# A change to a kernel

A Trainium2 kernel in raw Bass. Each change is traced through the code before it is run; then its result is given, and at the end why.

## The inputs

From the reference program:

~~~python
D_MODEL = 1024
BATCH = 1
SEQ = 256
DEPTH = 1
HEAD_DIM = 64
N_Q_HEADS = 8
N_KV_HEADS = 2
Q_GROUP = N_Q_HEADS // N_KV_HEADS
Q_WIDTH = N_Q_HEADS * HEAD_DIM
KV_WIDTH = N_KV_HEADS * HEAD_DIM
AXIS_DIM = HEAD_DIM // 2
ROPE_THETA = 10000.0
Q_BLOCK = 128
GRID_W = 64
LRU_WIDTH = D_MODEL
LRU_BLOCKS = 16
LRU_BLOCK_W = LRU_WIDTH // LRU_BLOCKS
CONV_WIDTH = 4
CONV_PAD = (1, 2)
RG_C = 8.0
N_BRANCHES = 2
IN_WIDTH = Q_WIDTH + 2 * KV_WIDTH + 2 * LRU_WIDTH + N_BRANCHES * D_MODEL
SPLITS = (Q_WIDTH, Q_WIDTH + KV_WIDTH, Q_WIDTH + 2 * KV_WIDTH,
          Q_WIDTH + 2 * KV_WIDTH + LRU_WIDTH, Q_WIDTH + 2 * KV_WIDTH + 2 * LRU_WIDTH)
N_EXPERTS = 32
TOP_K = 4
D_FF = D_MODEL
SWIGLU_LIMIT = 7.0
SWIGLU_ALPHA = 1.702
DISPATCH_BLOCK = 256
NORM_EPS = 1e-6
kernel_name = 'hybrid_gqa_rglru_moe_encoder'
_drawn_inputs = setup_inputs
def setup_inputs(seed: int = 0) -> dict:
    key = jax.random.key(seed)
    ks = jax.random.split(key, 24)
    f32 = jnp.float32
    nrm = lambda k, shape, fan_in: jax.random.normal(k, shape, f32) * (fan_in ** -0.5)
    small = lambda k, shape: 0.01 * jax.random.normal(k, shape, f32)
    gain = lambda k, shape: 1.0 + 0.05 * jax.random.normal(k, shape, f32)
    u = jax.random.uniform(ks[13], (DEPTH, 2, LRU_WIDTH), f32, 0.9, 0.999)
    s = u ** (1.0 / RG_C)
    lru_lambda = jnp.log(s) - jnp.log1p(-s)
    return {
        'x': jax.random.normal(ks[0], (BATCH, SEQ, D_MODEL), f32),
        'norm1_g': gain(ks[1], (DEPTH, D_MODEL)),
        'w_in': nrm(ks[2], (DEPTH, D_MODEL, IN_WIDTH), D_MODEL),
        'b_in': small(ks[3], (DEPTH, IN_WIDTH)),
        'q_norm_g': gain(ks[4], (DEPTH, HEAD_DIM)),
        'k_norm_g': gain(ks[5], (DEPTH, HEAD_DIM)),
        'conv_w': nrm(ks[6], (DEPTH, CONV_WIDTH, LRU_WIDTH), CONV_WIDTH),
        'conv_b': small(ks[7], (DEPTH, LRU_WIDTH)),
        'lru_wa': nrm(ks[8], (DEPTH, 2, LRU_BLOCKS, LRU_BLOCK_W, LRU_BLOCK_W), LRU_BLOCK_W),
        'lru_ba': small(ks[9], (DEPTH, 2, LRU_BLOCKS, LRU_BLOCK_W)),
        'lru_wi': nrm(ks[10], (DEPTH, 2, LRU_BLOCKS, LRU_BLOCK_W, LRU_BLOCK_W), LRU_BLOCK_W),
        'lru_bi': small(ks[11], (DEPTH, 2, LRU_BLOCKS, LRU_BLOCK_W)),
        'lru_lambda': lru_lambda,
        'w_attn_o': nrm(ks[14], (DEPTH, Q_WIDTH, D_MODEL), Q_WIDTH),
        'w_lru_o': nrm(ks[15], (DEPTH, LRU_WIDTH, D_MODEL), LRU_WIDTH),
        'w_out': nrm(ks[16], (DEPTH, D_MODEL, D_MODEL), D_MODEL),
        'norm2_g': gain(ks[17], (DEPTH, D_MODEL)),
        'w_router': nrm(ks[18], (DEPTH, D_MODEL, N_EXPERTS), D_MODEL),
        'b_router': small(ks[19], (DEPTH, N_EXPERTS)),
        'w_gu': nrm(ks[20], (DEPTH, N_EXPERTS, D_MODEL, 2 * D_FF), D_MODEL),
        'b_gu': small(ks[21], (DEPTH, N_EXPERTS, 2 * D_FF)),
        'w_down': nrm(ks[22], (DEPTH, N_EXPERTS, D_FF, D_MODEL), D_FF),
        'b_down': small(ks[23], (DEPTH, N_EXPERTS, D_MODEL)),
        'final_g': gain(ks[12], (D_MODEL,)),
    }
def setup_inputs(seed=0):
    import zlib
    import numpy as np
    out = dict(_drawn_inputs(seed))
    spreads = {}
    factors = {'q_norm_g': 3.595,
     'k_norm_g': 3.316,
     'lru_ba': 22.193,
     'lru_bi': 13.862,
     'b_gu': 8.0,
     'b_down': 8.0}
    for name, (base, spread) in spreads.items():
        noise = np.random.default_rng([zlib.crc32(name.encode()), seed]).standard_normal(out[name].shape)
        drawn = base * np.exp(spread * noise) if base else spread * noise
        out[name] = __import__('jax').numpy.asarray(drawn.astype(out[name].dtype))
    for name, factor in factors.items():
        out[name] = (out[name] * factor).astype(out[name].dtype)
    return out
~~~

## The kernel

This version passes the check below. Parts that the changes do not touch are left out, as marked.

~~~python
import numpy as np
import concourse.bass as bass
from concourse import mybir
from contextlib import ExitStack
P = 128
D = 1024
TOK = 256
T = TOK // P
KD = D // P
HD = 64
NQ, NKV = 8, 2
NH = NQ + NKV
QW, KVW = NQ * HD, NKV * HD
QKV = QW + 2 * KVW
GRID_W = 64
# ... lines 16 to 19 left out
NE, TOPK = 32, 4
FF = 1024
LIMIT, ALPHA = 7.0, 1.702
BANK = 512
# ... lines 24 to 27 left out
UNROLL = 4
AHEAD = 2
CAP = 64
ROUNDS = TOK // CAP
# ... lines 32 to 36 left out
def encoder_layer(nc, x, consts, squares, rows, pre, w_lru, w_gu, w_down, b_down, out):
# ... lines 38 to 41 left out
    with ctx:
        def sb(name, shape, dt=f32):
            return ctx.enter_context(nc.sbuf_tensor(name, shape, dt))
        def sem(name):
            return ctx.enter_context(nc.semaphore(name))
# ... lines 47 to 112 left out
        pair_out = [lru[:, 5120:6144], lru[:, 6144:7168]]
        sel_next, sel_gate = by_t(lru[:, 7168:7296]), by_t(lru[:, 7296:7552])
        sgT = [by_t(lru[:, 7552:7808]), by_t(lru[:, 7808:8064])]
# ... lines 116 to 137 left out
        x2_cols = lambda t, h: x2[:, t, h * BANK:(h + 1) * BANK].rearrange("p (r q) -> p q r", r=4)
        bdn, gateT = pair_out[1][0:NE, :], sgT[1][0:NE, :, :]
        gv = gub.rearrange("p (j h n) -> p j h n", j=KD, h=2)
        as3 = lambda b: b.rearrange("p (j n) -> p j n", j=KD)
        ps = ctx.enter_context(nc.psum_tensor("ps", [P, 8, BANK], f32))
        def half(bank, h):
            return ps[:, bank, h * TOK:(h + 1) * TOK]
        cst_in, tables_in, sq_in, bias_in, late_in, out_done_dma = (
            sem(n) for n in ("cst_in", "tables_in", "sq_in", "bias_in", "late_in", "out_stored"))
        x_in = [sem(f"x_in{t}") for t in range(T)]
        ident_in, first_half = sem("ident_in"), sem("first_half_in")
        slot_full = [sem(f"slot_full{i}") for i in range(SLOTS)]
        extra_full = [sem(f"extra_full{i}") for i in range(2)]
        half_full = sem("half_full")
        router_in = sem("router_weights_in")
        lruw_in = sem("lru_weights_in")
        split_hi, split_lo = sem("chunk_high"), sem("chunk_low")
        h_hi, h_lo = sem("h_high"), sem("h_low")
        lru_free, rec_ok, rec_high, rec_low, attn_high, attn_low = (
            sem(n) for n in ("lru_scaled", "recurrent_ok", "recurrent_high", "recurrent_low", "attn_high", "attn_low"))
        chunk_used = [sem(f"chunk_used{j}") for j in range(PER)]
        gu_done, dn_done = chunk_used[3], chunk_used[5]
        v_step, a_step = sem("v_step"), sem("a_step")
        sq_sum, var_inv, rstd_ok, normed = sem("sq_sum"), sem("var_inv"), sem("rstd_ok"), sem("normed")
        tposed, hT_v = sem("tposed"), sem("hT_v")
        ones_ok, rstd_row, first_high = sem("ones_ok"), sem("rstd_row"), sem("first_h_high")
        group_done, group_read = sem("group_done"), sem("group_read")
        qkv_done, qkv_ok = sem("qkv_done"), sem("qkv_ok")
        conv_ok, conv_half = sem("conv_ok"), sem("conv_half")
        margins = sem("margins")
        gate_ps, gate_read, lru_x, lru_t, lru_w, lru_s, lru_unit = (
            sem(n) for n in ("lru_gate_ps", "lru_gate_read", "lru_exp", "lru_t", "lru_w", "lru_s", "lru_unit"))
        gelu_ok, xT_v, xT_a, wrg_ok, warm_ok = (
            sem(n) for n in ("gelu_ok", "x2T_v", "x2T_a", "router_weights_ok", "warm_ok"))
        tables_ok, scale_ok = sem("rope_tables_ok"), sem("q_scale_ok")
        lam_e, lam_ok, hb_ok = sem("lam_exp"), sem("lam_ok"), sem("half_bias_ok")
        qk_inv, qk_rs, rot_ok, qk_tp, qk_cp = sem("qk_inv"), sem("qk_rs"), sem("rot_ok"), sem("qk_tposed"), sem("qk_copied")
        score_ps, max_ok, exp_ok, prob_ok, pT_ps, pT_ok, pv_ps, attn_ok = (
            sem(n) for n in ("score_ps", "max_ok", "exp_ok", "prob_ok", "probT_ps", "probT_ok", "pv_ps", "attn_ok"))
        branch_ps, merged_ok, mixed_ps, x2_ok = sem("branch_ps"), sem("merged_ok"), sem("mixed"), sem("x2_ok")
        logit_ps, top_ok, ex_ok, mask_ok, rank_ps, gateT_ps, cols_ok, passes_ok, tri_ok = (
            sem(n) for n in ("logit_ps", "top_ok", "top_exp_ok", "mask_ok", "rank_ps", "gateT_ps",
                             "cols_ok", "passes_ok", "tri_ok"))
        sel_ok, xg_ps, xg_cp, xT_ps, xg_ok, gu_v, gu_a, tp_ps, tp_read, sgate_ok, sg_ps, sg_ok = (
            sem(n) for n in ("sel_ok", "xg_ps", "xg_copied", "xgT_ps", "xg_ok", "gu_copied_v", "gu_copied_a", "tp_ps",
                             "tp_read", "sel_gate_ok", "sgT_ps", "sgT_ok"))
        g_ok, sig_ok, u_ok, a1_ok, act_ok, out_ok, y_ok = (
            sem(n) for n in ("g_clamped", "sigmoid_ok", "u_clamped", "gated_ok", "act_ok", "out_ok", "y_ok"))
# ... lines 186 to 192 stand in the diff
        CHUNKS, UNIT = 8, CH // 2
        PLACE = [2 * (c % PAIRS) for c in range(CHUNKS)]
        UNITS = [(8, 0), (8, 1), (9, 0), (9, 1), (10, 0), (10, 1), (11, 0), (11, 1), (13, 0), (13, 1),
                 (12, 0), (12, 1), (14, 0), (14, 1)]
        UNIT_SLOT = [4, 5, 0, 1, 4, 5, 0, 1, LOWS, 4, 5, 0, 1, LOWS]
        UNIT_FREED = [(group_done, 16), (group_done, 16), (group_done, 20), (group_done, 20), (group_done, 26),
                      (group_done, 28), (group_done, 30), (group_done, 32), (gate_ps, 32), (branch_ps, 2),
                      (branch_ps, 3), (branch_ps, 4), (branch_ps, 6), (branch_ps, 7)]
        BR_UNIT, MIX_UNIT = 4, 10
        SLOT_ORDER = [2, 3, 4, 5, 0, 1, LOWS, SLOTS - 1]
        EARLIER = [PLACE.count(s) + UNIT_SLOT.count(s) for s in range(SLOTS - 1)] + [1]
        FREED = {2: (group_done, 24), 4: (branch_ps, KD), 5: (mixed_ps, 1), 0: (mixed_ps, 2), 1: (mixed_ps, 3),
                 LOWS: (mixed_ps, 4)}
        EXTRA = (42, 43)
        HALF = 41
        SP_UNROLL = 2 * UNROLL
        RING_CHUNKS = [k for k in range(PER * SP_UNROLL) if k not in EXTRA]
        SINGLES = len(RING_CHUNKS) - 2
        def chunk_no(n, j):
            return j if isinstance(n, int) and n == 0 else PER * n - 2 + j
        def step_of(k):
            return (0, k) if k < 4 else divmod(k + 2, PER)
        def extra_rows(x, r):
            return late[:, r * 2048:(r + 1) * 2048] if x == 0 else (pbuf, xr_flat)[r][:, 0:2048]
        def slot(s):
            return ring[s]
        CONSUMED = ([(group_done, 4), (group_done, 8), (qkv_done, T), (qkv_done, 2 * T)]
                    + [(group_done, 12)])
        IN_CHUNK, Q_CHUNK = [0, 1, 4, 5, 6, 7], 2
        CAST_V, UNIT_CAST_V = (5,), (2, 3)
        SCORES_AT, VALUES_FROM, VALUES_AT = (16, 19, 22, 25), (19, 22, 25, 28), (21, 23, 26, 29)
        def casts_before(c):
            return 2 * sum(b not in CAST_V for b in range(c))
        WIDTH = [KD * 2 * KVW if c == Q_CHUNK + 1 else CH for c in range(CHUNKS)]
        def low(c):
            return ring_r[PLACE[c]][:, 0:WIDTH[c]]
        def high(c):
            return ring_r[PLACE[c] + 1][:, 0:WIDTH[c]]
# ... lines 231 to 253 left out
        LAST_AFTER = [(nj[0] + (1 if nj[1] < 4 else AHEAD), nj[1]) for nj in (divmod(j - SLOTS, PER) for j in range(2))]
# ... lines 255 to 260 left out
        def _(sp):
# ... lines 262 to 265 left out
            def expert_load(k):
# ... lines 267 to 269 left out
                if i >= SLOTS:
                    n0, j0 = step_of(RING_CHUNKS[i - SLOTS])
                    sp.wait_ge(chunk_used[j0], n0 + 1 if j0 < 4 else n0 + AHEAD)
                elif s in FREED:
# ... lines 274 to 285 left out
            for c in range(1, CHUNKS):
# ... lines 287 to 289 left out
                if c == 1:
                    sp.dma_start(pbuf[:, 0:QKV + HD], rows[0:1, 0:QKV + HD].to_broadcast([P, QKV + HD])
                                 ).then_inc(bias_in, 16)
                    sp.dma_start(gain_k, rows[0:1, QKV + QW:QKV + QW + HD].to_broadcast([P, HD])).then_inc(bias_in, 16)
                    o = QKV + NH * HD
                    sp.dma_start(brt[:, :], rows[0:1, o:o + NE].to_broadcast([P, NE])).then_inc(bias_in, 16)
                if c == 2:
                    sp.dma_start(cst[:, C_COS:C_WR], consts[:, C_COS:C_WR]).then_inc(tables_in, 16)
                    for h in range(2):
                        for b in range(2):
                            of, to = slice(64 * h, 64 * h + 64), slice(b, P, 2)
# ... lines 301 to 336 left out
            n_pass = sp.value_load(passes[0:1, 0:1], min_val=NE, max_val=NE * ROUNDS)
            n_last = sp.value_load(passes[0:1, 1:2], min_val=NE - UNROLL, max_val=NE * ROUNDS - UNROLL)
            def loop_load(n, i, g, e):
                s = SLOT_ORDER[(PER * i - 2 + 2 * g - len(EXTRA)) % SLOTS]
                n0, j0 = divmod(2 * g + 1 - SLOTS, PER)
                sp.wait_ge(chunk_used[j0], sp.snap(n + (i + n0 + (1 if j0 < 4 else AHEAD))))
                sp.dma_start(pair[s // 2][:, :], pair_src(bass.ds(e, 1), g)).then_inc(slot_full[s], 16)
            def last_load(i, j):
                s = SLOT_ORDER[(PER * i - 2 + j - len(EXTRA)) % SLOTS]
                n0, j0 = divmod(j - SLOTS, PER)
                sp.wait_ge(chunk_used[j0], sp.snap(n_last + (i + n0 + (1 if j0 < 4 else AHEAD))))
                e = NE - UNROLL + i
                sp.dma_start(slot(s), expert_src(e if j < 4 else e - 1, j)).then_inc(slot_full[s], 16)
            with sp.Fori(SP_UNROLL, n_last, UNROLL) as n:
                for i in range(UNROLL):
                    e = sp.snap(sp.to_reg((n + i) & (NE - 1)), min_val=0, max_val=NE - 1)
                    e_before = sp.snap(sp.to_reg((n + i - 1) & (NE - 1)), min_val=0, max_val=NE - 1)
                    for g in range(PER // 2):
                        loop_load(n, i, g, e if g < 2 else e_before)
            for i in range(UNROLL):
                for j in range(PER):
                    last_load(i, j)
            for j, (after, used) in enumerate(LAST_AFTER):
                sp.wait_ge(chunk_used[used], sp.snap(n_pass + after))
# ... lines 361 to 363 left out
            for n in range(2 * T):
                t, cols = n // 2, slice((n % 2) * BANK, (n % 2 + 1) * BANK)
# ... lines 366 to 369 left out
        def _(act):
# ... lines 371 to 381 left out
            def split_high(c, parts=range(2)):
# ... lines 383 to 385 left out
                for i in parts:
                    if c == 0:
                        act.wait_ge(*((first_half, 16), landed(0))[i])
                    nc.scalar.activation(high(c)[:, i * w:(i + 1) * w], whole(c)[:, i * w:(i + 1) * w],
                                         ACT.Copy).then_inc(split_hi, 1)
            def unit_split_high(u):
                act.wait_ge(*unit_landed(u))
                nc.scalar.activation(unit_high(u), unit_whole(u), ACT.Copy).then_inc(split_hi, 1)
            def group(i):
# ... lines 395 to 402 left out
                elif i < 16:
# ... lines 404 to 422 left out
            def lru_decay(u, part):
# ... lines 424 to 431 left out
                elif part == 1:
# ... lines 433 to 442 left out
            def copy_qk():
                for j in range(2):
                    act.wait_ge(qk_tp, j + 1)
                    nc.scalar.activation(qT[:, 2 * j:2 * j + 2, :].rearrange("p a n -> p (a n)"), ps[:, j, :],
                                         ACT.Copy).then_inc(qk_cp, 1)
                act.wait_ge(qk_tp, 3)
                nc.scalar.activation(kT[:, :, :].rearrange("p a n -> p (a n)"), ps[:, 2, :], ACT.Copy).then_inc(qk_cp, 1)
# ... lines 450 to 453 left out
            root(1, slice(0, T))
# ... lines 455 to 457 left out
            nc.scalar.activation(hT_hi[:, 0:4], hT[:, 0:4], ACT.Copy).then_inc(first_high, 1)
# ... lines 459 to 499 left out
            def pair_probs(j):
# ... lines 501 to 503 left out
                nc.scalar.activation(pbuf[:, 2 * T * TOK:], ps[:, 2:4, :].rearrange("p b n -> p (b n)"),
                                     ACT.Copy).then_inc(pT_ok, 1)
# ... lines 506 to 508 left out
            def recurrent_high(u):
# ... lines 510 to 512 left out
                nc.scalar.activation(rec_hi[u], xc[:, 4 * u:4 * u + 4, :], ACT.Copy).then_inc(rec_high, 1)
            def attention_high():
                act.wait_ge(attn_ok, NQ // 2)
                nc.scalar.activation(attn_hi, attnT[:, :, :], ACT.Copy).then_inc(attn_high, 1)
# ... lines 517 to 530 left out
            pair_probs(1)
            lru_decay(1, 2)
            pair_exps(2)
            group_pair(22)
            lru_root(1)
            pair_probs(2)
            pair_exps(3)
            group_pair(24)
            recurrent_high(0)
            unit_split_high(4)
            group_pair(26)
            pair_probs(3)
            unit_split_high(5)
            group_pair(28)
            recurrent_high(1)
            attention_high()
            unit_split_high(6)
            group_pair(30)
            load_sqrt_table(2)
            for u in range(7, len(UNITS)):
                unit_split_high(u)
            act.wait_ge(out_ok, 1 + AHEAD)
            act.dma_start(bdn, b_down).then_inc(late_in, 16)
            for t in range(T):
                act.wait_ge(x2_ok, 2 * t + 2)
                nc.scalar.activation(qT_flat, x2[:, t, :], ACT.Square, accum_out=ssum[:, t:t + 1]).then_inc(sq_sum, 1)
                act.wait_ge(tposed, KD + 2 * t + 2)
                nc.scalar.activation(x2T[:, t, 4:8, :].rearrange("p k n -> p (k n)"), ps[:, 5, :],
                                     ACT.Copy).then_inc(xT_a, 1)
                root(2 + t, slice(t, t + 1))
            for t in range(T):
                act.wait_ge(top_ok, t + 1)
                nc.scalar.activation(ex4[:, t, :], top8[:, t, 0:TOPK], ACT.Exp, bias=nmax[:, t:t + 1],
                                     accum_out=esum[:, t:t + 1]).then_inc(ex_ok, 1)
            act.wait_ge(logit_ps, T)
            o = QKV + NH * HD
            act.dma_start(fin_g, rows[0:1, o + NE:o + NE + D].to_broadcast([P, D])).then_inc(late_in, 16)
            def at_least(sem_, value):
                act.wait_ge(sem_, value if isinstance(value, int) else act.snap(value))
# ... lines 570 to 581 stand in the diff
                at_least(gu_done, n + 1)
# ... lines 583 to 589 stand in the diff
                step(n, n % UNROLL, n == 0)
            act.wait_ge(passes_ok, 2)
            n_pass = act.value_load(passes[0:1, 0:1], min_val=NE, max_val=NE * ROUNDS)
            n_last = act.value_load(passes[0:1, 1:2], min_val=NE - UNROLL, max_val=NE * ROUNDS - UNROLL)
            with act.Fori(SP_UNROLL, n_last, UNROLL) as n:
                for i in range(UNROLL):
                    step(n + i, i)
# ... lines 597 to 603 stand in the diff
                                     ps[:, 2 * t:2 * t + 2, :], ACT.Square,
                                     accum_out=ssum[:, t:t + 1]).then_inc(sq_sum, 1)
                root(4 + t, slice(t, t + 1))
        @block.vector
        def _(dve):
            steps = [0]
            def link(ins):
                steps[0] += 1
                ins.then_inc(v_step, 1)
                dve.wait_ge(v_step, steps[0])
            def inverse_variance(sums, value):
                dve.wait_ge(sq_sum, value)
                link(nc.vector.tensor_scalar(sums, sums, 1.0 / D, EPS, ALU.mult, ALU.add))
                nc.vector.reciprocal(sums, sums).then_inc(var_inv, 1)
            def rstd_diagonal():
                dve.wait_ge(ident_in, 16)
                dve.wait_ge(rstd_ok, 1)
                for t in range(T):
                    nc.vector.tensor_scalar(diag[:, t * P:(t + 1) * P], ident, rstd[:, t:t + 1], None,
                                            ALU.mult).then_inc(normed, 1)
            def normalized():
                dve.wait_ge(rstd_row, 1)
                link(nc.vector.tensor_copy(rstd_sb, half(*rstd_ps)))
                for k in range(KD):
                    nc.vector.scalar_tensor_tensor(out=hT[:, k, :], in0=half(k // 2, k % 2),
                                                   scalar=cst[:, C_G1 + k:C_G1 + k + 1], in1=rstd_sb,
                                                   op0=ALU.mult, op1=ALU.mult).then_inc(hT_v, 1)
            nc.vector.memset(warm, 1.0).then_inc(warm_ok, 1)
            nc.vector.memset(all_ones, 1.0).then_inc(ones_ok, 1)
            nc.vector.memset(xr[:, :, 0:PAD_L], 0.0)
            nc.vector.memset(xr[:, :, PAD_L + TOK:], 0.0).then_inc(margins, 1)
            dve.wait_ge(cst_in, 16)
            nc.vector.tensor_scalar(hb, hb, 0.5, None, ALU.mult).then_inc(hb_ok, 1)
            nc.vector.tensor_scalar(cst[:, C_LB:C_LB + 32], cst[:, C_LB:C_LB + 32], 0.5, None,
                                    ALU.mult).then_inc(hb_ok, 1)
            inverse_variance(ssum, T)
            def high_part(dst, whole):
                return nc.vector.tensor_copy(dst, whole)
# ... lines 642 to 728 left out
            sides = ((slice(0, NQ), NQ, cos_q, sin_q), (slice(NQ, NH), NKV, cos_k, sin_k))
            for t in range(T):
                s5 = qk4[:, t].rearrange("p h (a b i) -> p h a b i", a=2, b=2)
                d5 = v3.rearrange("p h (a b i) -> p h a b i", a=2, b=2)
                for hs, n, cos, sin in sides:
# ... lines 734 to 750 left out
            rows = lambda b: b.rearrange("p (d c n) -> p d c n", d=2, c=4)
            def lru_input(u):
                dve.wait_ge(gate_read, 16 * (u + 1))
                for d in range(2):
                    link(nc.vector.scalar_tensor_tensor(out=rows(lruI)[:, d], in0=rows(lruI)[:, d], scalar=1.0,
# ... lines 756 to 763 left out
            def lru_scan(u):
                dve.wait_ge(lru_free, u + 1)
                for c in range(4):
                    for d in range(2):
                        a, b, h = rows(lruA)[:, d, c, :], rows(lruI)[:, d, c, :], rows(lruR)[:, d, c, :]
# ... lines 769 to 773 left out
            def lru_sum(u):
                nc.vector.tensor_tensor(xc[:, 4 * u:4 * u + 4, :], rows(lruR)[:, 0], rows(lruR)[:, 1],
                                        ALU.add).then_inc(lru_unit, 1)
            def recurrent_branch(u):
# ... lines 778 to 780 left out
                cs = slice(4 * u, 4 * u + 4)
                nc.vector.tensor_tensor(xc[:, cs, :], xc[:, cs, :], gelu[:, cs, :], ALU.mult).then_inc(rec_ok, 1)
            def recurrent_low(u):
                dve.wait_ge(rec_high, u + 1)
                cs = slice(4 * u, 4 * u + 4)
# ... lines 786 to 863 left out
            nc.vector.memset(pair_out[1], 0.0).then_inc(out_ok, 1 + AHEAD)
            nc.vector.memset(sgT[1], 0.0).then_inc(zeros, 1)
            nc.vector.memset(sgT[0], 0.0).then_inc(zeros, 1)
# ... lines 867 to 869 left out
            def second_residual(n):
# ... lines 871 to 875 left out
                nc.vector.scalar_tensor_tensor(out=x2_cols(t, h), in0=as_cols(ps[:, n, :]), scalar=0.5,
                                               in1=as_cols(x_sb[:, t, h * BANK:(h + 1) * BANK]), op0=ALU.mult,
# ... lines 878 to 929 left out
            def value(v):
                return v if isinstance(v, int) else dve.snap(v)
# ... lines 932 to 938 left out
            nc.vector.tensor_scalar(passes[:, 1:2], rnd, float(NE), -float(UNROLL), ALU.mult, ALU.add).then_inc(passes_ok, 1)
# ... lines 940 to 944 left out
            nc.vector.tensor_copy(gateT, ps[0:NE, 6, 0:TOK].rearrange("p (t n) -> p t n", t=T)).then_inc(sg_ok, 2)
            dve.wait_ge(cols_ok, ROUNDS - 1)
            dve.wait_ge(mask_ok, T + 1)
            def column(n):
                return slice(n, n + 1) if isinstance(n, int) else bass.ds(dve.snap(n), 1)
# ... lines 950 to 954 left out
            def step(n, i, last=False):
                n1 = value(n + 1)
                if not last:
                    select(n + 2)
                o = i % 2 * CAP
                e = column(n if isinstance(n, int) else n & (NE - 1))
                for t in range(T):
                    nc.vector.tensor_scalar(sel_gate[:, t, o:o + CAP], slotno[:, 0:CAP], rank_col[:, t, column(n)],
                                            gate[:, t, e], ALU.is_equal, ALU.mult).then_inc(sgate_ok, 1)
                if i % 2 == 1:
                    dve.wait_ge(sg_ps, n1)
                    nc.vector.tensor_copy(sgT[i // 2], ps[:, 6, 0:T * P].rearrange("p (t n) -> p t n", t=T)
                                          ).then_inc(sg_ok, 2)
                dve.wait_ge(gu_done, n1)
                nc.vector.tensor_copy(gu_sb[:, 0:BANK], ps[:, 4, :]).then_inc(gu_v, 1)
                if not last:
                    scale_gathered(n + 1, i + 1)
                dve.wait_ge(tp_ps, n1)
                if isinstance(n, int):
                    bias = cst[:, C_BGU + 16 * n:C_BGU + 16 * (n + 1)]
                else:
                    bias = cst[:, bass.ds(dve.snap((n & (NE - 1)) * 16) + C_BGU, 16)]
                tp0 = 6 if isinstance(n, int) and n == 0 else 4
                nc.vector.tensor_tensor(gub.rearrange("p (j n) -> p j n", j=16),
                                        ps[:, tp0:tp0 + 2, :].rearrange("p b (j n) -> p (b j) n", n=CAP),
                                        bias.unsqueeze(2).to_broadcast([P, 16, CAP]), ALU.add).then_inc(tp_read, 1)
                dve.wait_ge(tp_read, n1)
                nc.vector.tensor_scalar(gv[:, :, 0, :], gv[:, :, 0, :], LIMIT, None, ALU.min).then_inc(g_ok, 1)
                nc.vector.tensor_scalar(gv[:, :, 1, :], gv[:, :, 1, :], LIMIT, -LIMIT, ALU.min, ALU.max).then_inc(u_ok, 1)
                dve.wait_ge(g_ok, n1)
                dve.wait_ge(u_ok, n1)
                nc.vector.scalar_tensor_tensor(out=gv[:, :, 1, :], in0=gv[:, :, 1, :], scalar=1.0, in1=gv[:, :, 0, :],
                                               op0=ALU.add, op1=ALU.mult).then_inc(a1_ok, 1)
                dve.wait_ge(a1_ok, n1)
                dve.wait_ge(sig_ok, n1)
                nc.vector.tensor_tensor(actT[i % 2], gv[:, :, 1, :], as3(sig), ALU.mult).then_inc(act_ok, 1)
            select(1)
            for n in range(SP_UNROLL):
                step(n, n % UNROLL)
            n_pass = dve.value_load(passes[0:1, 0:1], min_val=NE, max_val=NE * ROUNDS)
            n_last = dve.value_load(passes[0:1, 1:2], min_val=NE - UNROLL, max_val=NE * ROUNDS - UNROLL)
            with dve.Fori(SP_UNROLL, n_last, UNROLL) as n:
                for i in range(UNROLL):
# ... lines 998 to 1005 stand in the diff
                dve.wait_ge(rstd_ok, 4 + t)
                for h in range(2):
                    cols = slice(h * BANK, (h + 1) * BANK)
                    nc.vector.scalar_tensor_tensor(out=x_sb[:, t, cols], in0=ps[:, 2 * t + h, :], scalar=rstd[:, t:t + 1],
                                                   in1=fin_g[:, cols], op0=ALU.mult, op1=ALU.mult).then_inc(fin_ok, 1)
        @block.gpsimd
        def _(pool):
            pool.wait_ge(bias_in, 48)
            pool.wait_ge(tables_in, 16)
            halves = lambda b: b.rearrange("p t (a b i) -> p t a b i", a=2, b=2)
            cos_in, sin_in = (cst[:, o:o + T * HD].rearrange("p (t d) -> p t d", t=T) for o in (C_COS, C_SIN))
            for gain, cos, sin in ((gain_q, cos_q, sin_q), (gain_k, cos_k, sin_k)):
                nc.gpsimd.tensor_tensor(cos, cos_in, gain.unsqueeze(1).to_broadcast([P, T, HD]),
                                        ALU.mult).then_inc(tables_ok, 1)
                other = gain.rearrange("p (a b i) -> p a b i", a=2, b=2)
                for b in range(2):
                    nc.gpsimd.tensor_tensor(halves(sin)[:, :, :, b], halves(sin_in)[:, :, :, b],
                                            other[:, :, 1 - b].unsqueeze(1).to_broadcast([P, T, 2, HD // 4]),
                                            ALU.mult).then_inc(tables_ok, 1)
        @block.tensor
        def _(pe):
            def chunk_in(c):
                pe.wait_ge(split_lo, c + 1)
            def product(dst, sides, start=True, stop=True, ahead=()):
                for q, (a, b) in enumerate(((0, 0), (1, 0), (0, 1))):
                    for signal, value in (ahead[q] if ahead else ()):
                        pe.wait_ge(signal, value)
                    for k, (st, mv) in enumerate(sides):
                        ins = nc.tensor.matmul(dst, st[a], mv[b], start=start and q == 0 and k == 0,
                                               stop=stop and q == 2 and k == len(sides) - 1)
                return ins
            def chunk(c, k):
                return [b.rearrange("p (k n) -> p k n", k=k) for b in (high(c), low(c))]
            def unit(u, k):
                return [b.rearrange("p (k n) -> p k n", k=k) for b in (unit_high(u), unit_low(u))]
            def transposes(rows):
                for t in range(T):
                    pe.wait_ge(x_in[t], 16)
                    for k in range(KD):
                        o = (k % 2) * TOK + t * P
                        ins = nc.tensor.transpose(ps[:, k // 2, o:o + P], rows[:, t, k::KD], ident)
                        if t == T - 1:
                            ins.then_inc(tposed, 1)
            def rstd_rows():
                pe.wait_ge(ones_ok, 1)
                for t in range(T):
                    pe.wait_ge(normed, t + 1)
                    cols = slice(t * P, (t + 1) * P)
                    ins = nc.tensor.matmul(half(*rstd_ps)[:, cols], all_ones, diag[:, cols], start=True, stop=True)
                ins.then_inc(rstd_row, 1)
            def group(i):
# ... lines 1057 to 1067 left out
                cols = slice((i % per) * P, (i % per + 1) * P)
# ... lines 1069 to 1106 left out
            for part in range(2):
# ... lines 1108 to 1110 left out
                for t in range(T):
                    toks = slice(t * P, (t + 1) * P)
# ... lines 1113 to 1133 left out
            def scores(j):
                if j >= 1:
                    pe.wait_ge(exp_ok, 2 * T * j)
                for t in range(T):
                    for a in range(2):
                        rs = slice(64 * a, 64 * a + 64)
                        ins = nc.tensor.matmul(ps[:, a, t * TOK:(t + 1) * TOK], qT[rs, j, t * P:(t + 1) * P],
                                               kT[rs, 2 * j // (NQ // NKV), :], start=True, stop=True)
# ... lines 1142 to 1179 left out
            def branches(g):
                first = 12 * g
                if g >= 2:
                    pe.wait_ge(merged_ok, g - 1)
                w = [[b[:, q % BLOCKS, :] for b in w_br[q // BLOCKS]] for q in range(first, first + 12)]
                recurrent = [(w[k], (rec_hi[k // 4][:, k % 4, :], rec_lo[:, k, :])) for k in range(KD)]
                attention = [(w[KD + k], (attn_hi[:, k, :], attn_lo[:, k, :])) for k in range(4)]
                u = BR_UNIT + (first + KD - 1) // BLOCKS
# ... lines 1188 to 1197 left out
                u = BR_UNIT + (first + 11) // BLOCKS
# ... lines 1199 to 1201 left out
            def mix_bank(n, c):
                w = unit(MIX_UNIT + c // 2, 2)
                toks, o = slice(n // 2 * P, (n // 2 + 1) * P), (n % 2) * BANK
                return product(ps[:, n, :], [((merged_hi[:, c, toks], merged_lo[:, c, toks]),
                                              [b[:, c % 2, o:o + BANK] for b in w])],
# ... lines 1207 to 1229 left out
            def second_transposes(t):
# ... lines 1231 to 1233 left out
                for k in range(KD):
                    o = (k % 4) * P
                    bank = 4 + 2 * t if k < 4 else 5
                    ins = nc.tensor.transpose(ps[:, bank, o:o + P], x2[:, t, k * P:(k + 1) * P], ident)
# ... lines 1238 to 1278 left out
            def at_least(sem_, value):
                pe.wait_ge(sem_, value if isinstance(value, int) else pe.snap(value))
            def gather_tile(t):
                for h in range(2):
                    ins = nc.tensor.matmul(ps[64 * h:64 * h + 64, 7, :], sel_next[:, t, :],
                                           x2[:, t, h * BANK:(h + 1) * BANK], start=(t == 0), stop=(t == T - 1))
                return ins
            def gather(n):
                at_least(sel_ok, n * T + T)
# ... lines 1288 to 1290 left out
            def gathered_transposes(n):
                at_least(xg_cp, n + 1)
# ... lines 1293 to 1295 left out
            def scatter(pair, n, opens=False, last=False):
                return nc.tensor.matmul(ps[:, n, :], sgT[pair][:, n // 2, :],
                                        pair_out[pair][:, (n % 2) * BANK:(n % 2 + 1) * BANK], start=opens, stop=last)
            def ring_ready(c, n, i, single):
# ... lines 1300 to 1304 left out
                if isinstance(n, int) or c % 2 == 0:
                    at_least(slot_full[s], before + 16 * (EARLIER[s] + c // SLOTS + 1))
                elif single:
# ... lines 1308 to 1311 left out
            def gate_up(n, i, j, single=False):
                c = chunk_no(n, j) if isinstance(n, int) else j - 2
                if isinstance(n, int) and c in EXTRA:
                    x = EXTRA.index(c)
                    pe.wait_ge(extra_full[x], 16 * (x + 1))
                    rows = [extra_rows(x, r) for r in range(2)]
                else:
                    s = ring_ready(c, n, i, single)
                    rows = [slot(s)[:, r * 2048:(r + 1) * 2048] for r in range(2)]
                    if isinstance(n, int) and c == HALF:
                        pe.wait_ge(half_full, 16)
                        rows[1] = x_flat
                for r in range(2):
                    k = 2 * j + r
                    for b in range(2):
                        for side in range(2):
                            o = side * FF + b * BANK
                            ins = nc.tensor.matmul(ps[64 * side:64 * side + 64, 4 + b, :], xgT[i % 2][:, k, :],
                                                   rows[r][:, o:o + BANK], start=(k == 0), stop=(k == KD - 1))
                ins.then_inc(chunk_used[j], 1)
            def down_rows(i, s, j, r, bank=6):
                w = slot(s).rearrange("p (r n) -> p r n", r=4)
                k = 4 * j + r
                for side in range(2):
                    ins = nc.tensor.matmul(ps[64 * side:64 * side + 64, bank, :], actT[(i - 1) % 2][:, k, :],
                                           w[:, r, side * BANK:(side + 1) * BANK], start=(k == 0), stop=(k == KD - 1))
                return ins
            def down_chunk(n, i, j, single):
                return ring_ready(PER * n - 2 + 4 + j if isinstance(n, int) else 2 + j, n, i, single)
            def down(n, i, s, j, rows=range(4)):
                for r in rows:
                    ins = down_rows(i, s, j, r)
                ins.then_inc(chunk_used[4 + j], 1 + AHEAD if isinstance(n, int) and n == 1 else 1)
            def step(n, i, first=False, last=False, single=False):
                at_least(xg_ok, n + 1)
                second = isinstance(n, int) and n == 1
                if not first and not second:
                    at_least(tp_read, n)
                gate_up(n, i, 0, single)
                if second:
# ... lines 1352 to 1358 stand in the diff
                    for t in range(T):
                        ins = nc.tensor.transpose(ps[:, 6, t * P:(t + 1) * P], sel_gate[:, t, :], ident)
                    ins.then_inc(sg_ps, 2)
# ... lines 1362 to 1371 stand in the diff
                if isinstance(n, int) and n >= UNROLL:
                    residual_in_bank(n - UNROLL)
                if not first:
                    at_least(act_ok, n)
                    if i % 2 == 1:
                        at_least(sg_ok, n + 3)
                    at_least(out_ok, n * 2 + 1)
                    s = down_chunk(n, i, 0, single)
                    down_rows(i, s, 0, 0)
                at_least(gu_v, n + 1)
                at_least(gu_a, n + 1)
                if first:
                    pe.wait_ge(sg_ok, 2)
                for j in range(KD):
                    if first and j == 4:
                        pe.wait_ge(xg_ok, 2)
                    bank = (6 if first else 4) + j // 4
                    ins = nc.tensor.transpose(ps[:, bank, j % 4 * P:(j % 4 + 1) * P], gu_sb[:, j::KD], ident)
                ins.then_inc(tp_ps, 1)
                if not first:
                    down(n, i, s, 0, range(1, 4))
                    down(n, i, down_chunk(n, i, 1, single), 1)
            pe.wait_ge(sel_ok, 1)
            gather_tile(0)
            ranks(1)
            keep_warm(5)
            pe.wait_ge(sel_ok, T)
            gather_tile(1).then_inc(xg_ps, 1)
            keep_warm(6)
            gathered_transposes(0)
            pe.wait_ge(mask_ok, T + 1)
            for t in range(T):
                ins = nc.tensor.transpose(ps[0:NE, 6, t * P:(t + 1) * P], gate[:, t, :], ident)
            ins.then_inc(gateT_ps, 1)
            keep_warm(3)
            step(0, 0, True)
            pe.wait_ge(late_in, 32)
            for n in range(1, SP_UNROLL):
                step(n, n % UNROLL)
            n_pass = pe.value_load(passes[0:1, 0:1], min_val=NE, max_val=NE * ROUNDS)
            n_last = pe.value_load(passes[0:1, 1:2], min_val=NE - UNROLL, max_val=NE * ROUNDS - UNROLL)
            with pe.Fori(SP_UNROLL, n_last, UNROLL) as n:
                for i in range(UNROLL):
                    step(n + i, i)
# ... lines 1416 to 1430 stand in the diff
    parts = [w_in[:, :, o:o + 512], w_in[:, :, o + 512:o + 1024], w_in[:, :, 0:QW]]
    gates = np.zeros((2, P, 4, 4, P), np.float32)
    for m, w in enumerate((a["lru_wa"][0, 0], a["lru_wi"][0, 0], a["lru_wa"][0, 1], a["lru_wi"][0, 1])):
        for r in range(2):
            rs = slice(64 * r, 64 * r + 64)
            gates[:, rs, m, :, rs] = w[r::2].reshape(2, 4, 64, 64).transpose(0, 2, 1, 3)
    kv = w_in[:, :, QW:QKV].reshape(P, -1)
    kv = np.concatenate([kv, np.zeros((P, CH - kv.shape[1]), np.float32)], axis=1)
    rest = [w_in[:, :, o + 1024 + 512 * i:o + 1536 + 512 * i] for i in range(6)]
    mix = [w.transpose(1, 0, 2) for w in a["w_out"][0].reshape(2, 4, P, D)]
    both = np.concatenate([a["w_lru_o"][0], a["w_attn_o"][0]]).reshape(12, P, KD, P).transpose(1, 2, 0, 3)
    both = both.reshape(P, 3, CH).transpose(1, 0, 2)
    chunks = parts + [kv] + rest + [both[0], both[1], mix[0], both[2], mix[1]]
    pre = np.stack([np.ascontiguousarray(c).reshape(P, CH) for c in chunks])
    chan = lambda v: v.reshape(-1, P).T
    rows = TOK // GRID_W
    f32 = np.float32
    inv = THETA ** (-np.arange(0, HD // 2, 2, dtype=f32) / (HD // 2))
    row = np.repeat(np.arange(rows), GRID_W).astype(f32)
    colm = np.tile(np.arange(GRID_W), rows).astype(f32)
    ang_r, ang_c = row[:, None] * inv[None], colm[:, None] * inv[None]
    cos = np.concatenate([np.cos(ang_r)] * 2 + [np.cos(ang_c)] * 2, axis=1).astype(f32)
    sin = np.concatenate([-np.sin(ang_r), np.sin(ang_r), -np.sin(ang_c), np.sin(ang_c)], axis=1).astype(f32)
    tiles = lambda t: t.reshape(T, P, HD).transpose(1, 0, 2).reshape(P, -1)
    lb = np.concatenate([chan(a[k][0, d]) for d in range(2) for k in ("lru_ba", "lru_bi")], axis=1)
    bgu = a["b_gu"][0].reshape(NE, 2, P, KD).transpose(2, 0, 3, 1).reshape(P, -1)
    wr = a["w_router"][0].reshape(P, KD * NE)
    consts = np.concatenate([
        a["norm1_g"][0].reshape(P, KD), a["norm2_g"][0].reshape(P, KD), chan(a["b_in"][0][QKV:]),
        *[chan(a["conv_w"][0, j]) for j in range(TAPS)], chan(a["conv_b"][0]), lb,
        chan(a["lru_lambda"][0, 0]), chan(a["lru_lambda"][0, 1]), tiles(cos), tiles(sin), bgu, wr], axis=1)
    squares = np.stack([np.eye(P), np.triu(np.ones((P, P)), 1), np.ones((P, P)),
                        np.tile(np.arange(CAP), (P, P // CAP))], axis=1).astype(f32)
    one_row = np.concatenate([a["b_in"][0][:QKV], np.tile(a["q_norm_g"][0], NQ), np.tile(a["k_norm_g"][0], NKV), a["b_router"][0],
                              a["final_g"]])[None]
    return {"x": a["x"].reshape(TOK, D), "consts": consts, "squares": squares, "rows": one_row, "pre": pre,
            "w_lru": gates.reshape(2, P, -1),
            "w_gu": a["w_gu"][0], "w_down": a["w_down"][0], "b_down": a["b_down"][0]}
# ... lines 1469 to 1482 left out
~~~

## The check

Each version is built for the chip and then run in the instruction-level simulator with its race detector on. The run must end, and the outputs must be finite and agree with the reference within bounds. A version can fail by a data race, a semaphore race, a deadlock, NaN or inf, wrong values, a read of memory that it has not written, or a refusal by the build. The simulator fills memory that was never written with NaN and refuses most reads of bytes that still belong to an earlier tile. The race detector takes semaphore waits and drains, with what follows from them, as order. Queue order serves between TensorE's matmuls and transposes, except in the row-tile case below; on another engine it does not order a compute instruction's write after an earlier compute instruction's read, whatever the distance. It also counts as data races, when nothing orders them, two engines on one PSUM bank and 32-partition quadrant, reads included; two matmuls from different row tiles of one tiling mode into one bank and quadrant; and two Pool instructions in which different Q7 cores both read or both write the same 16 partitions, the cores being counted from each operand's start partition. A wait on an engine's compute instruction covers its earlier compute instructions. Most reads of SBUF or PSUM bytes last written under another tensor's name are refused, padding included.

## Change 1, to the kernel above

~~~diff
--- before.py
+++ after.py
@@ -186,7 +186,9 @@
         fin_ok, zeros = sem("fin_ok"), sem("zeros_ok")
         mix_part = sem("mix_part")
         last_in = [sem(f"last_quarter_in{r}") for r in range(8)]
-        last_out = sem("last_out_v")
+        last_out, both_halves = sem("last_out_v"), sem("last_sel_both_halves")
+        out_30, out_31 = pair_out[0][:, 0:BANK], pair_out[0][:, BANK:2 * BANK]
+        HALF_COLS = BANK // 2
         block = ctx.enter_context(nc.Block())
         gu_pair = w_gu.rearrange("e (g p r) n -> e g p (r n)", g=2, r=4)
         dn_pair = w_down.rearrange("e (p r) n -> e p (r n)", r=KD)
@@ -570,12 +572,12 @@
             def gathered_copy(n):
                 at_least(xg_ps, n + 1)
                 nc.scalar.activation(xg_sb, ps[:, 7, :], ACT.Copy).then_inc(xg_cp, 1)
-            def down_copy(n, i, bank=6, sides=range(2)):
+            def down_copy(n, i):
                 at_least(dn_done, n + 1 + AHEAD)
                 rs = slice(64 * (i % 2), 64 * (i % 2) + 64)
-                for side in sides:
+                for side in range(2):
                     nc.scalar.activation(pair_out[i // 2 % 2][rs, side * BANK:(side + 1) * BANK],
-                                         ps[64 * side:64 * side + 64, bank, :], ACT.Copy).then_inc(out_ok, 1)
+                                         ps[64 * side:64 * side + 64, 6, :], ACT.Copy).then_inc(out_ok, 1)
             def step(n, i, first=False, last=False):
                 if not last:
                     gathered_copy(n + 1)
@@ -583,7 +585,10 @@
                 nc.scalar.activation(gu_sb[:, BANK:2 * BANK], ps[:, 5, :], ACT.Copy).then_inc(gu_a, 1)
                 at_least(g_ok, n + 1)
                 nc.scalar.activation(as3(sig), gv[:, :, 0, :], ACT.Sigmoid, scale=ALPHA).then_inc(sig_ok, 1)
-                if not first:
+                if last:
+                    at_least(dn_done, n + AHEAD)
+                    nc.scalar.activation(out_30, ps[:, 6, :], ACT.Copy).then_inc(out_ok, 2)
+                elif not first:
                     down_copy(n - 1, (i - 1) % UNROLL)
             gathered_copy(0)
             for n in range(SP_UNROLL):
@@ -597,7 +602,8 @@
             for i in range(UNROLL):
                 step(n_last + i, i, last=i == UNROLL - 1)
             load_sqrt_table(3)
-            down_copy(n_pass - 1, UNROLL - 1, 4, [0])
+            act.wait_ge(dn_done, act.snap(n_pass + AHEAD))
+            nc.scalar.activation(out_31[:, 0:HALF_COLS], ps[:, 4, 0:HALF_COLS], ACT.Copy).then_inc(out_ok, 1)
             for t in range(T):
                 act.wait_ge(y_ok, 2 * t + 2)
                 nc.scalar.activation(lruA[:, t * D:(t + 1) * D].rearrange("p (b n) -> p b n", b=2),
@@ -998,8 +1004,13 @@
                     step(n + i, i)
             for i in range(UNROLL):
                 step(n_last + i, i, last=i == UNROLL - 1)
+            dve.wait_ge(sg_ok, dve.snap(n_pass + 2))
+            dve.wait_ge(gu_done, dve.snap(n_pass + 0))
+            link(nc.vector.tensor_copy(sgT[0][0:64], sgT[1][0:64]))
+            link(nc.vector.tensor_copy(sgT[0][64:128], sgT[1][0:64]))
+            nc.vector.tensor_copy(sgT[1][0:64], sgT[1][64:128]).then_inc(both_halves, 1)
             dve.wait_ge(dn_done, dve.snap(n_pass + AHEAD))
-            nc.vector.tensor_copy(pair_out[1][64:128, BANK:2 * BANK], ps[64:128, 4, :]).then_inc(last_out, 1)
+            nc.vector.tensor_copy(out_31[:, HALF_COLS:], ps[:, 4, HALF_COLS:]).then_inc(last_out, 1)
             dve.wait_ge(late_in, 32)
             for t in range(T):
                 inverse_variance(ssum[:, t:t + 1], 2 * T + t + 1)
@@ -1352,7 +1363,8 @@
                     at_least(tp_read, 1)
                 if not last:
                     gather(n + 1)
-                gate_up(n, i, 1, single)
+                if not last:
+                    gate_up(n, i, 1, single)
                 if i % 2 == 1:
                     at_least(sgate_ok, n * T + T)
                     at_least(out_ok, n * 2 + 1)
@@ -1362,10 +1374,12 @@
                     opens = isinstance(n, int) and n == 1
                     scatter(1 - i // 2, 0, opens)
                     scatter(1 - i // 2, 1, opens)
-                gate_up(n, i, 2, single)
+                gate_up(n, i, 1 if last else 2, single)
                 if i % 2 == 1:
                     scatter(1 - i // 2, 2, opens)
                     scatter(1 - i // 2, 3, opens)
+                if last:
+                    gate_up(n, i, 2, single)
                 gate_up(n, i, 3, single)
                 if not last:
                     gathered_transposes(n + 1)
@@ -1416,15 +1430,23 @@
             for i in range(UNROLL):
                 step(n_last + i, i, last=i == UNROLL - 1, single=True)
             pe.wait_ge(act_ok, pe.snap(n_pass))
+            def side_scatter(sel, rows, t, side, last=False):
+                rs = slice(64 * side, 64 * side + 64)
+                return nc.tensor.matmul(ps[:, 2 * t + side, :], sel[rs, t, :], rows[rs, :], start=False, stop=last)
             for j in range(2):
                 for r in range(4):
+                    if j == 1 and r == 2:
+                        pe.wait_ge(both_halves, 1)
+                        pe.wait_ge(out_ok, pe.snap(n_pass * 2 + 1))
+                        for n in range(2 * T):
+                            side_scatter(sgT[0], out_30, n // 2, n % 2)
                     pe.wait_ge(last_in[4 * j + r], 16)
                     ins = down_rows(0, LAST_SLOTS[j], j, r, 4)
             ins.then_inc(dn_done, 1)
             pe.wait_ge(out_ok, pe.snap(n_pass * 2 + 2))
             pe.wait_ge(last_out, 1)
             for n in range(2 * T):
-                scatter(1, n, last=True).then_inc(y_ok, 1)
+                side_scatter(sgT[1], out_31, n // 2, n % 2, True).then_inc(y_ok, 1)
 def _layouts(a):
     w_in = a["w_in"][0].reshape(P, KD, -1)
     o = QKV
~~~

### Trace

1. Hunks in order.
- H1: new semaphore `both_halves`; views `out_30` = `pair_out[0][:, 0:512]`, `out_31` = `pair_out[0][:, 512:1024]`; `HALF_COLS` = 256.
- H2: `down_copy` loses its `bank` and `sides` arguments; always bank 6, both sides.
- H3: in the last ScalarE step, one copy of `ps[:, 6, :]` to `out_30`, `out_ok` += 2, after `dn_done`.
- H4: the ScalarE tail copies `ps[:, 4, 0:256]` to `out_31[:, 0:256]` after `dn_done >= n_pass + AHEAD`; `out_ok` += 1.
- H5: VectorE waits on `sg_ok` and `gu_done`, makes three copies among `sgT[0]` and `sgT[1]`, raises `both_halves`; its tail copy reads `ps[:, 4, 256:]` into `out_31[:, 256:]`.
- H6, H7: in the last TensorE step, chunks 1 and 2 of `gate_up` move later, around the `scatter` calls.
- H8: `side_scatter` matmuls with 64-partition operands into banks 0 to 3, four from `sgT[0]`/`out_30`, four from `sgT[1]`/`out_31`.

2. Counts, with N = `n_pass`; the last step has n = N-1, i = 3. `dn_done` is `chunk_used[5]`. The down of expert 0 runs in step 1 and adds 1 + AHEAD = 3, so after expert m the value is m + 3. The old call `down_copy(n - 1, ...)` waited for (n-1) + 1 + 2 = n + 2. H3 waits for `n + AHEAD` = n + 2, which is N + 1, the down of expert N-2. The tail `ins.then_inc(dn_done, 1)` brings it to N + 2, which both tail copies wait for.

3. `out_ok` starts at 3 from `memset(pair_out[1], 0.0)` and gains 2 per expert: 2m + 5 after expert m. After expert N-2 that is 2N + 1, matching `pe.wait_ge(out_ok, n_pass * 2 + 1)`. The H4 copy gives 2N + 2, matching the later wait. In the last step `at_least(out_ok, n * 2 + 1)` = 2N - 1 is met by the copies of expert N-3. H3 jumps from 2N-1 to 2N+1, and no printed wait uses 2N. All increments after the first come from ScalarE, one source.

4. H3, writing `out_30`: is `pair_out[0]` still being read? Its last readers are `scatter(1 - i // 2, 0..3)` in the last step, pair 0 since i // 2 = 1. They are issued before `gate_up(n, i, 3)`, whose last matmul raises `chunk_used[3]` = `gu_done` to N. ScalarE executes `at_least(gu_done, n + 1)` = N earlier in the same step. A wait on an engine's compute instruction covers its earlier compute instructions, and the Trainium skill, "TensorE: Matmul & The Clock Gate", states that matmuls start and end in program order. Closed. Bank 6 is read after `dn_done` N + 1; VectorE's read of bank 6 into `sgT[1]` raised `sg_ok` to N + 2, which TensorE awaited (`n + 3`) before `down_rows(i, s, 0, 0)`.

5. H6 and H7. For the last step the order is chunk 0, transposes to bank 6, scatter 0 and 1, chunk 1, scatter 2 and 3, chunk 2, chunk 3. Each chunk is still issued once, k runs 0 to 7 in order, `start` stays on k == 0 in banks 4 and 5, and scatters touch banks 0 to 3 only. The new waits ahead of chunk 1 are `sgate_ok` (VectorE raises it at the top of its step) and `out_ok` 2N - 1 (from ScalarE's previous step); neither depends on chunk 1, so no cycle forms.

6. H5, the `sgT` copies. `sg_ok` gets 2 from the `gateT` copy and 2 per odd step: n + 3 after step n, N + 2 after the last. That orders the reads after VectorE's own write of `sgT[1]`. Writing `sgT[0]` after the pair 0 scatters is ordered by `gu_done` N. Copy 1 puts expert N-2's rows on partitions 0-63, copy 2 on 64-127, and `link` makes copy 3, which overwrites `sgT[1][0:64]` with expert N-1's rows, wait for both readers. The `both_halves` increment covers the two earlier copies. Each copy has one SBUF input, 64 partitions starting at 0 or 64; the passing `down_copy` shifts partitions on ScalarE, and for a VectorE shift of 64 the Trainium skill does not say it is refused.

7. Values of `side_scatter`. `down_rows` puts side 0 on partitions 0-63 and side 1 on 64-127 of the bank, so `out_30[rs]` is side `side` for 64 slots. `sel[rs, t, :]` is [64, 128], `rows[rs, :]` is [64, 512], the output is [128, 512] in bank 2t + side, the same bank as `scatter` with n = 2t + side. `start=False` adds to the open sums. The arithmetic matches.

8. Row tiles. Side 0 operands start at partition 0 and side 1 at partition 64, two row tiles. For n = 0..3 the banks are 0, 1, 2, 3 and the sides 0, 1, 0, 1, in both groups. Each bank is written by one row tile of this mode only. The earlier scatters into these banks use 128 rows, another tiling mode, and were completed before `both_halves` through `gu_done`. The second group follows `last_out`. No conflict arises from these matmuls. `both_halves` depends on `act_ok`-stage work of step N-1 only, so no cycle.

9. The tail copies, H4 and H5. ScalarE: `act.wait_ge(dn_done, n_pass + AHEAD)`, then reads `ps[:, 4, 0:HALF_COLS]`. VectorE: `dve.wait_ge(dn_done, n_pass + AHEAD)`, then reads `ps[:, 4, HALF_COLS:]`. Before the change ScalarE read partitions 0-63 of bank 4 (`sides` = [0]) and VectorE read `ps[64:128, 4, :]`, different quadrants. Now both read all 128 partitions, all four quadrants of bank 4.

10. Does any wait order these two reads? Before its copy ScalarE waits on `dn_done` from TensorE's down rows. The last of those, which raises `dn_done`, follows `both_halves`, which VectorE raises before its tail copy, so nothing of that copy is covered. VectorE's wait on `dn_done` follows `out_ok` 2N + 1, the `out_30` copy, not the H4 copy (2N + 2). `out_ok` 2N + 2 and `last_out` are awaited only by TensorE afterwards. The body of `load_sqrt_table(3)` is left out; it stands before the `dn_done` wait. Both reads are released by one increment. The Trainium skill, "PSUM — Partial Sum Buffer", states that a ScalarE read and a VectorE read on one bank and quadrant collide even on disjoint columns, and the race detector counts such a pair.

11. The writes of those copies go to disjoint columns of `out_31` and follow `gu_done` N on both engines, so the SBUF side is clean; every byte of `out_31` is written before the second group reads it.

12. Weighing. Counts, values and row tiles close. The unordered ScalarE and VectorE reads of bank 4 hold on every schedule. A build refusal of the partition-shifted VectorE copies would come earlier, but no printed line or stated rule shows one. The forecast is a data race, a PSUM bank conflict on bank 4 at the tail.

Verdict before the run: it fails with a data race (chance of passing: 6 in 100).

### Result

The version failed with a data race.

~~~text
PsumBankConflict: PSUM bank conflict (core 0): Activation READ(ps) and the earlier DVE READ(ps) both use PSUM bank 4, partitions 0-31, and nothing orders them: the earlier instruction is DVE instruction #650 and engine Activation is only synchronized with DVE instructions through #649.
Prior Instruction I-2090 : DVE TensorCopy wait:S[chunk_used5]>=R[DVE_tmp_2080] out=[dt.float32@lru_set+5888:[[8192, 128], [1, 256]]] in=[dt.float32@ps_set+2304:[[4096, 128], [1, 256]]]  update:S[last_out_v]++1
Current Instruction I-916 : ACT Activation wait:S[chunk_used5]>=R[Activation_tmp_913] out=[dt.float32@lru_set+5632:[[8192, 128], [1, 256]]] in=[dt.float32@ps_set+2048:[[4096, 128], [1, 256]], 0, 1, 0] func=ActivationFunctionType.Copy  update:S[out_ok]++1
~~~

## Trying a fix

Steps 9 and 10 found it: DVE's I-2090 reads `ps_set+2304` and Activation's I-916 reads `ps_set+2048`, both bank 4 on 128 partitions, released by one `chunk_used5` count. Splitting the copies at partition 64 separates their quadrants without a new wait.

~~~diff
--- before.py
+++ after.py
@@ -189,5 +189,5 @@
         last_out, both_halves = sem("last_out_v"), sem("last_sel_both_halves")
         out_30, out_31 = pair_out[0][:, 0:BANK], pair_out[0][:, BANK:2 * BANK]
-        HALF_COLS = BANK // 2
+        HALF_ROWS = P // 2
         block = ctx.enter_context(nc.Block())
         gu_pair = w_gu.rearrange("e (g p r) n -> e g p (r n)", g=2, r=4)
@@ -604,5 +604,5 @@
             load_sqrt_table(3)
             act.wait_ge(dn_done, act.snap(n_pass + AHEAD))
-            nc.scalar.activation(out_31[:, 0:HALF_COLS], ps[:, 4, 0:HALF_COLS], ACT.Copy).then_inc(out_ok, 1)
+            nc.scalar.activation(out_31[0:HALF_ROWS, :], ps[0:HALF_ROWS, 4, :], ACT.Copy).then_inc(out_ok, 1)
             for t in range(T):
                 act.wait_ge(y_ok, 2 * t + 2)
@@ -1011,5 +1011,5 @@
             nc.vector.tensor_copy(sgT[1][0:64], sgT[1][64:128]).then_inc(both_halves, 1)
             dve.wait_ge(dn_done, dve.snap(n_pass + AHEAD))
-            nc.vector.tensor_copy(out_31[:, HALF_COLS:], ps[:, 4, HALF_COLS:]).then_inc(last_out, 1)
+            nc.vector.tensor_copy(out_31[HALF_ROWS:, :], ps[HALF_ROWS:, 4, :]).then_inc(last_out, 1)
             dve.wait_ge(late_in, 32)
             for t in range(T):
~~~

ScalarE reads partitions 0-63 of bank 4 and VectorE 64-127, so no quadrant is shared. The halves of `out_31` are disjoint and complete, and the second `side_scatter` group still waits for both. No count changes. The remaining risk is a hidden fault in that second group, whose matmuls from two row tiles raise `y_ok`; each bank keeps one row tile, so this weighs little. Chance of passing: 87 in 100.

The patched version passed the check.

The run confirms that the quadrant split clears the conflict and that the second `side_scatter` group, with its `y_ok` counts, passes; the patched version was not run on a chip. The patch cures the fault: the two reads may still overlap, on different quadrants. It gives up only the column split and keeps all else of the change. No other printed place needs mending. No hunk was tested alone, so none is proven by itself.

## Why change 1 failed

The deciding rule is the check's: two engines on one bank and 32-partition quadrant race unless something orders them, reads included. The page named in step 10 adds that colliding reads mostly return wrong data, so a chip would be harmed when they overlap (not run). The earlier kernel left these reads unordered too; partitions 0-63 against 64-127 protected it.

The trace in hindsight. The forecast was right; steps 9 and 10 decided it, and they hold. The counts recompute: `dn_done` N + 1 then N + 2, `out_ok` 2N + 1 then 2N + 2, `sg_ok` N + 2. The doubt of steps 6 and 12 about the partition-shifted VectorE copies is settled for the build and simulator, since the patched version keeps them and `side_scatter`; on the chip, not run. Step 10 had to leave open the left-out body of `load_sqrt_table(3)`; the message shows that it gave no order. No second fault showed in the run of the patched version.

To carry over. When a PSUM evacuation is divided between ScalarE and VectorE, list the bank and 32-partition quadrants each copy reads: a split by columns of one bank shares quadrants and needs an order between the two reads, by a wait or what follows from waits, while a split by quadrants or banks does not.
